# A change to a kernel

A Trainium2 kernel in Tile for eight cores. Each change is traced through the code before it is run; then its result is given, and at the end why.

## The inputs

From the reference program:

~~~python
D_MODEL = 1024
BATCH = 1
SEQ = 1024
DEPTH = 2
N_META = 16
CONV_CH = 512
CONV_K = 31
ATT_HEADS = 8
HEAD_DIM = 64
ATT_WIDTH = ATT_HEADS * HEAD_DIM
IDX_HEADS = 8
IDX_DIM = 64
TOPK_MAX = 256
Q_BLOCK = 128
ROPE_THETA = 10000.0
AB_SPLIT_WIDTHS = (CONV_CH, CONV_CH, ATT_WIDTH, ATT_WIDTH, ATT_WIDTH, IDX_HEADS * IDX_DIM, IDX_DIM, IDX_HEADS)
RNN_WIDTH = 1280
RNN_BLOCKS = 10
RNN_BLOCK_W = RNN_WIDTH // RNN_BLOCKS
RNN_CONV_K = 4
RG_C = 8.0
N_GROUPS = 4
EXPERTS_PER_GROUP = 8
N_EXPERTS = N_GROUPS * EXPERTS_PER_GROUP
TOP_K_INNER = 2
D_EXPERT = 512
EXPERT_BLOCK = 128
LN_EPS = 1e-5
DN_ALPHA = (2 * DEPTH) ** 0.25
DN_BETA = (8 * DEPTH) ** -0.25
N_EVEN = (DEPTH + 1) // 2
N_ODD = DEPTH // 2
kernel_name = 'hybrid_conv_dsa_rglru_hmoe'
~~~

The reference program's inputs, by name, type and shape, before any split over the cores:

~~~text
x: bfloat16 [1, 1024, 1024]
meta_tokens: bfloat16 [16, 1024]
ab_w_in: bfloat16 [1, 1024, 3144]
ab_conv_w: bfloat16 [1, 31, 512]
ab_conv_b: bfloat16 [1, 512]
ab_ln_g: bfloat16 [1, 512]
ab_ln_b: bfloat16 [1, 512]
ab_w_out: bfloat16 [1, 1024, 1024]
c_w_in: bfloat16 [1, 1024, 2560]
c_conv_w: bfloat16 [1, 4, 1280]
c_conv_b: bfloat16 [1, 1280]
c_gate_a_w: bfloat16 [1, 10, 128, 128]
c_gate_a_b: bfloat16 [1, 1280]
c_gate_x_w: bfloat16 [1, 10, 128, 128]
c_gate_x_b: bfloat16 [1, 1280]
c_lambda: bfloat16 [1, 1280]
c_w_out: bfloat16 [1, 1280, 1024]
moe_router_group_w: bfloat16 [2, 1024, 4]
moe_router_group_b: bfloat16 [2, 4]
moe_router_expert_w: bfloat16 [2, 1024, 32]
moe_router_expert_b: bfloat16 [2, 32]
moe_w_gate: bfloat16 [2, 32, 1024, 512]
moe_w_up: bfloat16 [2, 32, 1024, 512]
moe_w_down: bfloat16 [2, 32, 512, 1024]
ln_mix_g: bfloat16 [2, 1024]
ln_mix_b: bfloat16 [2, 1024]
ln_ffn_g: bfloat16 [2, 1024]
ln_ffn_b: bfloat16 [2, 1024]
~~~

## The kernel

This version passes the check below. Parts that the changes do not touch are left out, as marked.

~~~python
import numpy as np
import concourse.bass as bass
from concourse import mybir
from concourse.kernels.custom_comms.mesh import tile_mesh_allgather_device, tile_mesh_alltoall_device
BF = mybir.dt.bfloat16
F = mybir.dt.float32
I32 = mybir.dt.int32
ALU = mybir.AluOpType
ACT = mybir.ActivationFunctionType
AX = mybir.AxisListType
RG = [list(range(8))]
ALPHA = float(4.0 ** 0.25)
NEG = -1.0e30
ES = 12288
def input_shard_spec():
    return {"x": (None, ("core_a", "core_b", "hbm"), None)}
def _consts():
# ... lines 18 to 25 left out
    g = np.concatenate([ident, perm, U, ident * hi, ident * (np.float32(ALPHA) - hi)], axis=1).astype(ml_dtypes.bfloat16)
    small = np.zeros((128, 64), np.float32)
    small[:, 0:8] = 128.0 * np.arange(1, 9)
    small[:, 8:12] = np.arange(4)
    small[:, 12] = p
    small[:, 16:25] = np.arange(9)
    small[:, 26:30] = 128.0 * np.arange(4) + 1
    small[:, 32:48] = np.where(np.arange(16)[None] <= (p % 16)[:, None], 0.0, NEG)
    small[:, 48:64] = 0.5 ** (1 + np.arange(16))
    inv = (10000.0 ** (-2.0 * np.arange(32, dtype=np.float32) / 64)).astype(np.float32)
    rows = []
    for r in range(8):
# ... lines 38 to 41 left out
        rows.append(np.concatenate([np.cos(ang), np.sin(ang) * sg, thr], axis=1))
    return np.ascontiguousarray(g), np.ascontiguousarray(small), np.ascontiguousarray(np.stack(rows), dtype=np.float32)
def kernel(tc, ins, outs):
    nc = tc.nc
    V, S, G, PE, SY = nc.vector, nc.scalar, nc.gpsimd, nc.tensor, nc.sync
# ... lines 47 to 51 left out
    NIT = 15
    import contextlib
    with contextlib.ExitStack() as top:
        pp = top.enter_context(tc.sbuf_pool(name="persist", bufs=1))
        Wbig = pp.tile([128, 4 * ES], BF, name="Wbig")
        Wo = pp.tile([128, 10240], BF, name="Wo")
        cst = pp.tile([128, 640], BF, name="cst")
        identb, permb, Ub = cst[:, 0:128], cst[:, 128:256], cst[:, 256:384]
# ... lines 60 to 64 left out
        small = pp.tile([128, 64], F, name="small")
# ... lines 66 to 79 left out
        wq = Wbig[:, 2 * ES:4 * ES].rearrange("p (c k n) -> p c k n", c=6, k=8)
        w_in = ins["ab_w_in"][0].rearrange("(k p) n -> p k n", p=128)
        def expert_dma(l, j, parts=(0, 1, 2)):
            base = j * ES
            for i in parts:
                load_w(Wbig[:, base + i * 4096: base + (i + 1) * 4096].rearrange("p (k n) -> p k n", k=(8, 8, 4)[i]),
                       ins[("moe_w_gate", "moe_w_up", "moe_w_down")[i]][l, bass.ds(pid + 8 * j, 1)].rearrange("o (k p) n -> p (o k) n", p=128))
# ... lines 87 to 93 left out
        def ln_rows(wp, ps, hb, y=None):
            if y is None:
# ... lines 96 to 104 left out
            V.scalar_tensor_tensor(out=y, in0=ps[:, 0:1024], scalar=mv[:, 0:1], in1=lg[:, 0], op0=ALU.subtract, op1=ALU.mult)
            for i in range(2):
                V.scalar_tensor_tensor(out=hb[:, i * 512:(i + 1) * 512], in0=y[:, i * 512:(i + 1) * 512], scalar=rsd[:], in1=lg[:, 1, i * 512:(i + 1) * 512], op0=ALU.mult, op1=ALU.add)
        def ln_meta(wp, ps, hb, y):
            q = wp.tile([16, 4], F, name="lnm")
            S.activation(out=y, in_=ps, func=ACT.Identity, accum_out=q[:, 0:1])
            G.tensor_scalar(out=q[:, 1:2], in0=q[:, 0:1], scalar1=-1.0 / 1024, scalar2=None, op0=ALU.mult)
            S.activation(out=hb, in_=y, func=ACT.Square, bias=q[:, 1:2], accum_out=q[:, 2:3])
            G.tensor_scalar(out=q[:, 2:3], in0=q[:, 2:3], scalar1=1.0 / 1024, scalar2=1e-5, op0=ALU.mult, op1=ALU.add)
            G.tensor_tensor(out=q[:, 2:3], in0=q[:, 2:3], in1=mhalf[0:16], op=ALU.pow)
            G.tensor_tensor(out=q[:, 3:4], in0=q[:, 1:2], in1=q[:, 2:3], op=ALU.mult)
            S.activation(out=y, in_=y, func=ACT.Identity, scale=q[:, 2:3], bias=q[:, 3:4])
            G.tensor_tensor(out=y, in0=y, in1=lg[0:16, 0], op=ALU.mult)
            G.tensor_tensor(out=hb, in0=y, in1=lg[0:16, 1], op=ALU.add)
        def hold(dst, src):
            G.tensor_copy(dst, src)
        with contextlib.ExitStack() as st:
            m0 = st.enter_context(tc.sbuf_pool(name="m0", bufs=1))
# ... lines 123 to 131 stand in the diff
            rt = m0.tile([128, 289], F, name="rt")
            rtq = m0.tile([128, 288], F, name="rtq")
            cwr = m0.tile([34, 512], BF, name="cwr")
            SY.dma_start(out=xo[:], in_=ins["x"][0])
            SY.dma_start(out=wk[:, :, 64:136], in_=w_in[:, :, 3072:3144])
            S.dma_start(out=cst[:], in_=gtab[:, :])
            S.dma_start(out=xm[:], in_=ins["meta_tokens"][:, :])
            S.dma_start(out=rt[:], in_=rtab[bass.ds(pid, 1)].rearrange("o p n -> p (o n)"))
            S.dma_start(out=cwr[0:31, :], in_=ins["ab_conv_w"][0])
            for i, nm in enumerate(("ab_conv_b", "ab_ln_g", "ab_ln_b")):
                S.dma_start(out=cwr[31 + i:32 + i, :], in_=ins[nm][0:1, :])
# ... lines 143 to 145 left out
            io1152 = Wbig[:, 22224:24304].bitcast(F)
            G.iota(io1152, pattern=[[1, 1040]], base=0, channel_multiplier=0, allow_small_or_imprecise_dtypes=True)
            G.iota(io16[:], pattern=[[1, 640]], base=1, channel_multiplier=0, allow_small_or_imprecise_dtypes=True)
            cbias = m0.tile([128, 1040], BF, name="cbias")
            V.memset(onec[:], 1.0)
            V.memset(onesb[:], 1.0)
            KV = Wbig[:, 21072:22224]
            kTm = m0.tile([128, 5, 16], BF, name="kTm")
            vm = m0.tile([16, 512], BF, name="vm")
            qT = m0.tile([128, 4, 144], BF, name="qT")
            qiT = m0.tile([128, 4, 128], BF, name="qiT")
            wif = m0.tile([128, 8], F, name="wif")
            cw = m0.tile([128, 4, 204], BF, name="cw")
            ah = m0.tile([128, 4, 30], BF, name="ah")
            KVa = m0.tile([128, 8, 1152], BF, name="KVa")
            aha = m0.tile([128, 9, 120], BF, name="aha")
            cat = m0.tile([128, 8, 144], BF, name="cat")
            xT = hT
            tp = mit()[:].bitcast(BF).rearrange("p (a b) -> p a b", a=8)
            for k in range(8):
                PE.transpose(tp[:, k], xo[:, k * 128:(k + 1) * 128], identb)
            V.tensor_copy(xT[:, :, 0:128], tp)
            tp = mit()[:].bitcast(BF).rearrange("p (a b) -> p a b", a=8)
            for k in range(8):
                PE.transpose(tp[:, k, 0:16], xm[:, k * 128:(k + 1) * 128], identb[0:16, 0:16])
            V.tensor_copy(xT[:, :, 128:144], tp[:, :, 0:16])
            V.tensor_copy(wk[:, :, 0:64], wk[:, :, 64:128])
            G.tensor_scalar(out=rtq[:], in0=rt[:, 0:288], scalar1=0.125, scalar2=None, op0=ALU.mult)
            DG = Wbig[:, 0:15872].rearrange("p (t k n) -> p t k n", t=4, k=31)
            cwt = mit()[:].bitcast(BF)
            for t in range(4):
                PE.transpose(cwt[:, t * 34:(t + 1) * 34], cwr[:, t * 128:(t + 1) * 128], identb[0:34, 0:34])
            cwb = m0.tile([128, 4, 34], BF, name="cwb")
            cvf = m0.tile([128, 4, 3], F, name="cvf")
# ... lines 180 to 182 left out
            V.tensor_copy(cwh[:], cwb[:, :, 0:31])
            V.tensor_copy(cvf[:, :, 1:3], cwb[:, :, 32:34])
            V.tensor_copy(cvf[:, :, 0:1], cw3[:, :, 31:32])
            def diag_pool(t):
                G.tensor_tensor(out=DG[:, t], in0=identb.unsqueeze(1).to_broadcast([128, 31, 128]),
                                in1=cwb[:, t, 0:31].unsqueeze(2).to_broadcast([128, 31, 128]), op=ALU.mult)
            def diag_dve(t):
                for k in range(31):
# ... lines 191 to 204 stand in the diff
                V.tensor_tensor(out=t2[:, 0:n], in0=r3, in1=sinb, op=ALU.mult)
                for eng, dst, lo, hi in adds:
                    eng.tensor_tensor(out=dst, in0=t1[:, 0:n, lo:hi], in1=t2[:, 0:n, lo:hi], op=ALU.add)
            def proj(ps, lhs_of, n):
                for i in range(n):
                    for k in range(8):
                        PE.matmul(ps[:, i * 144:(i + 1) * 144], lhsT=lhs_of(i, k), rhs=xT[:, k, :], start=(k == 0), stop=(k == 7))
            def wcol(c, half):
                return lambda i, k: wq[:, c, k, (half * 2 + i) * 128:(half * 2 + i + 1) * 128]
            ps = sct()
            proj(ps, lambda i, k: wk[:, k, 0:128], 1)
            rope(ps, 1, rt, [(V, KV[:, 512:640].unsqueeze(1), 0, 128), (V, kTm[:, 4:5, :], 128, 144)])
            for half in range(2):
                ps = sct()
                proj(ps, wcol(0, half), 2)
                rope(ps, 2, rt, [(V, KV[:, half * 256:(half + 1) * 256].rearrange("p (t n) -> p t n", t=2), 0, 128),
                                 (V, kTm[:, half * 2:half * 2 + 2, :], 128, 144)])
            pv = mit()
            for k in range(8):
# ... lines 224 to 230 stand in the diff
                load_w(wq[:, c], w_in[:, :, offs[c]:offs[c] + 512])
# ... lines 232 to 238 stand in the diff
            V.tensor_scalar(out=wif[:], in0=pw[:, 0:8], scalar1=float(8 ** -0.5 * 64 ** -0.5), scalar2=None, op0=ALU.mult)
# ... lines 240 to 246 stand in the diff
            pv = mit()
            for k in range(8):
                PE.matmul(pv[0:16, :], lhsT=xT[:, k, 128:144], rhs=wq[:, 1, k, :], start=(k == 0), stop=(k == 7))
            S.copy(vm[:], pv[0:16, :])
            SY.dma_start(out=small[:], in_=stab[:, :])
            for l in range(2):
                S.dma_start(out=wr[:, l, :, 0:4], in_=ins["moe_router_group_w"][l].rearrange("(k p) n -> p k n", p=128))
                S.dma_start(out=wr[:, l, :, 4:36], in_=ins["moe_router_expert_w"][l].rearrange("(k p) n -> p k n", p=128))
# ... lines 255 to 304 stand in the diff
                sg = wp.tile([128, 2, 144], F, name="sg")
                S.activation(out=sg[:], in_=pg[:, 0:288].rearrange("p (t n) -> p t n", t=2), func=ACT.Tanh, scale=0.5)
                proj(pa, wcol(4, half), 2)
                p3 = pa[:, 0:288].rearrange("p (t n) -> p t n", t=2)
                for d0, s0, n in ((30, 0, 128), (188, 128, 16)):
                    V.scalar_tensor_tensor(out=cw[:, half * 2:half * 2 + 2, d0:d0 + n], in0=sg[:, :, s0:s0 + n], scalar=1.0, in1=p3[:, :, s0:s0 + n], op0=ALU.add, op1=ALU.mult)
            G.memset(cw[:, :, 158:188], 0.0)
            G.tensor_copy(ah[:], cw[:, :, 128:158])
            tile_mesh_allgather_device(tc, aha[:, 1:9, :], ah[:].rearrange("p t n -> p (t n)"), "R p f -> S p R f", replica_groups=RG)
            G.tensor_copy(aha[:, 0, :].rearrange("p (t n) -> p t n", t=4), cw[:, :, 174:204])
            G.tensor_copy(cw[:, :, 0:30], aha[:, bass.ds(pid, 1), :].rearrange("p o (t n) -> p (o t) n", t=4))
# ... lines 316 to 323 stand in the diff
            G.memset(of[:], 1.0 / 512)
            pcs = []
            for i in range(2):
                pc = mit()
                pcs.append(pc)
                for t in (2 * i, 2 * i + 1):
                    for k in range(31):
                        PE.matmul(pc[:, (t % 2) * 174:(t % 2 + 1) * 174], lhsT=DG[:, t, k], rhs=cw[:, t, k:k + 174], start=(k == 0), stop=(k == 30))
            expert_dma(0, 0)
            zr = Wo[:, 8192:9216]
            G.memset(zr, 0.0)
# ... lines 335 to 343 stand in the diff
                    PE.matmul(pm[:, 0:174], lhsT=of[:], rhs=yc[:, t], start=(t == 0), stop=(t == 3))
                mn = m0.tile([128, 174], F, name="mn")
                S.copy(mn[:], pm[:, 0:174])
                G.tensor_tensor(out=yc[:], in0=yc[:], in1=mn[:].unsqueeze(1).to_broadcast([128, 4, 174]), op=ALU.subtract)
                G.tensor_tensor(out=sq[:], in0=yc[:], in1=yc[:], op=ALU.mult)
            def conv_out():
                pm2 = mit()
                for t in range(4):
                    PE.matmul(pm2[:, 0:174], lhsT=of[:], rhs=sq[:, t], start=(t == 0), stop=(t == 3))
                rs = m0.tile([128, 174], F, name="mn2")[:]
                S.activation(out=rs, in_=pm2[:, 0:174], func=ACT.Identity, bias=eps[:])
                r0 = rt[:, 0:174]
                r1 = rtq[:, 0:174]
                V.tensor_scalar(out=r1.bitcast(I32), in0=rs.bitcast(I32), scalar1=1, scalar2=None, op0=ALU.logical_shift_right)
                V.tensor_scalar(out=r0.bitcast(I32), in0=r1.bitcast(I32), scalar1=-1, scalar2=0x5f3759df, op0=ALU.mult, op1=ALU.add)
                for _ in range(4):
                    G.tensor_tensor(out=r1, in0=r0, in1=r0, op=ALU.mult)
                    G.tensor_tensor(out=r1, in0=r1, in1=rs, op=ALU.mult)
                    G.tensor_scalar(out=r1, in0=r1, scalar1=-0.5, scalar2=1.5, op0=ALU.mult, op1=ALU.add)
                    G.tensor_tensor(out=r0, in0=r0, in1=r1, op=ALU.mult)
# ... lines 364 to 369 stand in the diff
                    G.tensor_tensor(out=cat[:, 0:4, d0:d0 + n], in0=sq[:, :, s0:s0 + n], in1=yc[:, :, s0:s0 + n], op=ALU.add)
            mskb = m0.tile([128, 1040], BF, name="mskb")
            lo_t = m0.tile([128, 1], F, name="lo_t")
            rng = m0.tile([128, 1], F, name="rng")
            Rt = m0.tile([128, 16], F, name="Rt")
            mid = m0.tile([128, 1], F, name="mid")
            mm = m0.tile([128, 1], F, name="mm")
# ... lines 377 to 379 left out
            V.tensor_reduce(out=lo_t[:], in_=acc[:], axis=AX.X, op=ALU.min)
            V.tensor_reduce(out=rng[:], in_=acc[:], axis=AX.X, op=ALU.max)
            V.tensor_tensor(out=rng[:], in0=rng[:], in1=lo_t[:], op=ALU.subtract)
            V.tensor_scalar(out=Rt[:], in0=small[:, 48:64], scalar1=rng[:], scalar2=None, op0=ALU.mult)
            V.tensor_tensor(out=mid[:], in0=lo_t[:], in1=Rt[:, 0:1], op=ALU.add)
            V.tensor_tensor(out=acc[:], in0=acc[:], in1=cbias[:], op=ALU.add)
            junk = Wbig[:, 20032:20560]
            junk2 = Wbig[:, 20560:21072]
            for it in range(NIT):
# ... lines 389 to 444 stand in the diff
            V.tensor_copy(cat[:, 4:8, 0:128], tpa[:, 0:4])
# ... lines 446 to 454 stand in the diff
                    PE.matmul(pom[0:16, c * 512:(c + 1) * 512], lhsT=cat[:, k, 128:144], rhs=wov[:, k, c * 512:(c + 1) * 512], start=False, stop=(k == 7))
            ln_rows(m0, po, pay[:, 0:1024], acc[:, 0:1024])
            ln_meta(m0, pom[0:16, 0:1024], payM[:, 0:1024], Wo[0:16, 8192:10240].bitcast(F))
        def make_hT(psp, srcO, srcM):
            if srcO is not None:
                tp = psp.tile([128, 8, 128], BF, name="tph")
                for k in range(8):
                    PE.transpose(tp[:, k], srcO[:, k * 128:(k + 1) * 128], identb)
                V.tensor_copy(hT[:, 0:4, 0:128], tp[:, 0:4])
                S.copy(hT[:, 4:8, 0:128], tp[:, 4:8])
            if srcM is not None:
                tp = psp.tile([128, 8, 128], BF, name="tph")
                for k in range(8):
                    PE.transpose(tp[:, k, 0:16], srcM[:, k * 128:(k + 1) * 128], identb[0:16, 0:16])
                V.tensor_copy(hT[:, :, 128:144], tp[:, :, 0:16])
        def route(wp, psp, l, rows, c0, Gout):
            n = "%d" % rows
            pl = psp.tile([128, 36], F, name="pl")
            for k in range(8):
                PE.matmul(pl[0:rows, :], lhsT=hT[:, k, c0:c0 + rows], rhs=wr[:, l, k, :], start=(k == 0), stop=(k == 7))
# ... lines 475 to 477 left out
            V.tensor_reduce(out=mx[:], in_=L[:, 0:4], axis=AX.X, op=ALU.max)
            tg = wp.tile([rows, 4], F, name="tg" + n)
            V.tensor_scalar(out=tg[:], in0=L[:, 0:4], scalar1=mx[:], scalar2=None, op0=ALU.subtract)
            eg = wp.tile([rows, 4], F, name="eg" + n)
            gp = wp.tile([rows, 1], F, name="gp" + n)
            S.activation(out=eg[:], in_=tg[:], func=ACT.Exp, accum_out=gp[:])
# ... lines 484 to 486 left out
            V.tensor_tensor(out=el[:], in0=L[:, 4:36].rearrange("p (a b) -> p a b", a=4), in1=tg2[:].unsqueeze(2).to_broadcast([rows, 4, 8]), op=ALU.add)
# ... lines 488 to 491 left out
            V.tensor_tensor(out=dd[:], in0=m8[:, 0:1], in1=m8[:, 1:2], op=ALU.subtract)
            gg = wp.tile([rows, 3], F, name="gg" + n)
            S.activation(out=gg[:, 0:1], in_=dd[:], func=ACT.Tanh, scale=0.5)
            V.reciprocal(gp[:], gp[:])
            V.tensor_scalar(out=gp[:], in0=gp[:], scalar1=0.5, scalar2=None, op0=ALU.mult)
            V.tensor_scalar(out=gg[:, 1:2], in0=gg[:, 0:1], scalar1=1.0, scalar2=gp[:], op0=ALU.add, op1=ALU.mult)
            V.scalar_tensor_tensor(out=gg[:, 2:3], in0=gp[:], scalar=2.0, in1=gg[:, 1:2], op0=ALU.mult, op1=ALU.subtract)
            t1 = wp.tile([rows, 32], F, name="rt1" + n)
            t2 = wp.tile([rows, 32], F, name="rt2" + n)
            V.tensor_scalar(out=t1[:], in0=elf, scalar1=m8[:, 0:1], scalar2=gg[:, 1:2], op0=ALU.is_equal, op1=ALU.mult)
            V.tensor_scalar(out=t2[:], in0=elf, scalar1=m8[:, 1:2], scalar2=gg[:, 2:3], op0=ALU.is_equal, op1=ALU.mult)
            V.tensor_tensor(out=t1[:], in0=t1[:], in1=t2[:], op=ALU.add)
            V.tensor_copy(Gout[:, 0:32], t1[:])
            V.tensor_tensor(out=Gout[:, 32:64], in0=t1[:], in1=Gout[:, 0:32], op=ALU.subtract)
# ... lines 506 to 510 left out
        def moe(l, nxt):
# ... lines 512 to 516 left out
            with contextlib.ExitStack() as st:
                mp = st.enter_context(tc.sbuf_pool(name="moe%d" % l, bufs=1))
                wp = st.enter_context(tc.sbuf_pool(name="moew%d" % l, bufs=1))
# ... lines 520 to 533 left out
                G.tensor_copy(aux[:, :, 0:1], smallb[:, 12:13].unsqueeze(1).to_broadcast([128, 9, 1]))
                G.tensor_copy(aux[:, :, 1:2], smallb[:, 16:25].unsqueeze(2))
                if meta:
                    G.memset(Gall[:, 8, :], 0.0)
                with tc.psum_pool(name="r%d" % l, bufs=1) as psp:
# ... lines 539 to 547 left out
                    V.tensor_copy(Gb[:, 0:nt].unsqueeze(3), Gall[:, 0:nt].rearrange("p t (j c) -> p t j c", c=8)[:, :, :, bass.ds(pid, 1)])
# ... lines 549 to 555 left out
                    with nc.allow_low_precision("gate parts: one of four is nonzero"):
                        V.tensor_reduce(out=aux[:, 0:nt, 2:4], in_=Gb[:, 0:nt].rearrange("p t (h e) -> p t h e", h=2), axis=AX.X, op=ALU.add)
# ... lines 558 to 560 left out
                    V.tensor_tensor(out=c8[:], in0=pos[:, :, nt:nt + 1].to_broadcast([128, 4, 8]),
                                    in1=small[:, 0:8].unsqueeze(1).to_broadcast([128, 4, 8]), op=ALU.is_gt)
                    ext = wp.tile([128, 4], F, name="ext")
                    V.tensor_reduce(out=ext[:], in_=c8[:], axis=AX.X, op=ALU.add)
# ... lines 565 to 567 left out
                    V.tensor_tensor(out=xex[:], in0=xin[:], in1=ext[:], op=ALU.subtract)
# ... lines 569 to 572 left out
                    def extra_sel(wx):
                        rel = wx.tile([128, 4], F, name="rel")
                        V.tensor_scalar(out=rel[:], in0=xex[:], scalar1=ict[:], scalar2=-1.0, op0=ALU.subtract, op1=ALU.mult)
# ... lines 576 to 579 left out
                        off = wx.tile([128, 4], F, name="off")
                        V.tensor_scalar(out=off[:], in0=rel[:], scalar1=1.0, scalar2=128.0, op0=ALU.add, op1=ALU.mult)
                        px = wx.tile([128, 4, 9], F, name="px")
                        V.tensor_tensor(out=px[:, :, 0:nt], in0=pos[:, :, 0:nt], in1=off[:].unsqueeze(2).to_broadcast([128, 4, nt]), op=ALU.subtract)
# ... lines 584 to 586 left out
                        V.tensor_tensor(out=qx[:, :, 0:nt], in0=qx[:, :, 0:nt], in1=ind[:].unsqueeze(2).to_broadcast([128, 4, nt]), op=ALU.mult)
                        exf = wx.tile([128, 1], F, name="exf")
                        V.tensor_tensor(out=i1[:], in0=ind[:], in1=small[:, 8:12], op=ALU.mult)
                        V.tensor_reduce(out=exf[:], in_=i1[:], axis=AX.X, op=ALU.add)
                        exi = wx.tile([128, 1], I32, name="exi")
                        V.tensor_scalar(out=exi[:], in0=exf[:], scalar1=float(ES), scalar2=None, op0=ALU.mult)
# ... lines 593 to 598 left out
                    V.tensor_tensor(out=sb_[:, :, 0:nt], in0=pos[:, :, 0:nt], in1=small[:, 26:30].unsqueeze(2).to_broadcast([128, 4, nt]), op=ALU.add)
# ... lines 600 to 602 left out
                    V.tensor_reduce(out=sid[:, 0:nt], in_=sa[:, :, 0:nt].rearrange("p e t -> p t e"), axis=AX.X, op=ALU.add)
# ... lines 604 to 623 left out
                    wu = psp.tile([128, 512], F, name="wu")
                    for _ in range(8):
                        PE.matmul(wu[:], lhsT=identb, rhs=OH[:, 0, 0:512], start=True, stop=True)
                    ti, gate, si = slots(wp, pt, 5, "")
                def gather(dst, ti, b):
                    G.indirect_dma_start(out=dst, out_offset=None, in_=hd[:, :], in_offset=bass.IndirectOffsetOnAxis(ap=ti[:, b:b + 1].bitcast(mybir.dt.uint32), axis=0))
                def scatter(src, si, b):
                    G.indirect_dma_start(out=yd[:, :], out_offset=bass.IndirectOffsetOnAxis(ap=si[:, b:b + 1].bitcast(mybir.dt.uint32), axis=0), in_=src, in_offset=None,
                                         bounds_check=1039, oob_is_err=False)
                def transp(psp, src, dst):
                    tp = psp.tile([128, 8, 128], BF, name="tpx")
                    for k in range(8):
                        PE.transpose(tp[:, k], src[:, k * 128:(k + 1) * 128], identb)
                    V.tensor_copy(dst[:, 0:4], tp[:, 0:4])
                    S.copy(dst[:, 4:8], tp[:, 4:8])
                def ffn_in(psp, xt, ebase, o, nm):
                    ps = psp.tile([128, 4, 128], F, name=nm)
                    for f in range(4):
                        for k in range(8):
                            PE.matmul(ps[:, f], lhsT=Wbig[:, bass.ds(ebase + o + k * 512 + f * 128, 128)], rhs=xt[:, k], start=(k == 0), stop=(k == 7))
# ... lines 644 to 650 left out
                def ffn_out(psp, hb, ebase, gcol, yout):
                    py = psp.tile([128, 1024], F, name="py", bufs=1)
                    for c in range(2):
                        for i in range(4):
                            PE.matmul(py[:, c * 512:(c + 1) * 512], lhsT=hb[:, i], rhs=Wbig[:, bass.ds(ebase + 8192 + i * 1024 + c * 512, 512)], start=(i == 0), stop=(i == 3))
                    S.activation(out=yout[:, 0:512], in_=py[:, 0:512], func=ACT.Copy, scale=gcol)
# ... lines 657 to 661 left out
                with tc.If(nreg > 1):
                    with tc.For_i(1, nreg) as _i:
                        with tc.sbuf_pool(name="lw%d" % l, bufs=1) as wx, tc.psum_pool(name="lp%d" % l, bufs=1) as psp:
# ... lines 665 to 668 left out
                            V.tensor_reduce(out=sid2[:, 0:nt], in_=px2[:, :, 0:nt].rearrange("p e t -> p t e"), axis=AX.X, op=ALU.add)
# ... lines 670 to 678 left out
                            exr2 = PE.value_load(exi2[0:1, 0:1], min_val=0, max_val=3 * ES)
# ... lines 680 to 683 left out
                with tc.sbuf_pool(name="fw%d" % l, bufs=2) as wx, tc.psum_pool(name="f%d" % l, bufs=2) as psp:
                    exr = PE.value_load(exi[0:1, 0:1], min_val=0, max_val=3 * ES)
                    eb = [0, ES, 2 * ES, 3 * ES, exr]
                    transp(psp, xg[:, order[0]], XT[:, order[0]])
                    pg = ffn_in(psp, XT[:, order[0]], eb[order[0]], 0, "pg")
                    for i, b in enumerate(order):
                        nb = order[i + 1] if i < 4 else None
                        if nb is not None:
# ... lines 692 to 694 left out
                        if nb is not None:
# ... lines 696 to 700 left out
                with tc.sbuf_pool(name="l%d" % l, bufs=1) as wx, tc.psum_pool(name="lnp%d" % l, bufs=1) as psp:
# ... lines 702 to 705 left out
                    po = psp.tile([128, 1024], F, name="po")
                    residual(po, 128, pay[:, 0:1024])
# ... lines 708 to 710 left out
                    for c in range(2):
                        for r in range(8):
                            PE.matmul(po[:, c * 512:(c + 1) * 512], lhsT=identb, rhs=RC[:, r, c * 512:(c + 1) * 512], start=False, stop=(r == 7))
                    ln_rows(wx, po, pay[:, 0:1024])
                    if meta:
                        for c in range(2):
                            for r in range(8):
                                PE.matmul(pom[0:16, c * 512:(c + 1) * 512], lhsT=identb[0:16, 0:16], rhs=RM[:, r, c * 512:(c + 1) * 512], start=False, stop=(r == 7))
# ... lines 719 to 721 left out
        cv = Wbig[:, 2 * ES:2 * ES + 20480].rearrange("p (c k n) -> p c k n", c=5, k=8)
        mA = top.enter_context(tc.sbuf_pool(name="mA", bufs=1))
# ... lines 724 to 727 left out
        cvf = mA.tile([128, 10, 6], F, name="cvf1")
# ... lines 729 to 733 left out
        def prep1():
            SY.dma_start(out=cvr[1:5, :], in_=ins["c_conv_w"][0])
            for i, nm in ((0, "c_gate_x_b"), (5, "c_lambda"), (32, "c_conv_b"), (64, "c_gate_a_b")):
                SY.dma_start(out=cvr[i:i + 1, :], in_=ins[nm][0:1, :])
            G.memset(onr[:], 1.0)
            G.memset(qrt[:], 0.25)
            with tc.psum_pool(name="pr1", bufs=1) as psp:
                tp = psp.tile([128, 10, 8], BF, name="tpc")
                for n in range(10):
                    PE.transpose(tp[:, n, 0:6], cvr[0:6, n * 128:(n + 1) * 128], identb[0:6, 0:6])
                V.tensor_copy(cvf[:], tp[:, :, 0:6])
            lam = cvf[:, :, 5]
            S.activation(out=hla[:], in_=lam, func=ACT.Abs)
            S.activation(out=hla[:], in_=hla[:], func=ACT.Exp, scale=-1.0)
            S.activation(out=hla[:], in_=hla[:], func=ACT.Ln, bias=onec[:, 0:1])
# ... lines 749 to 754 left out
        def after0(stage, t):
            if stage == "slots":
                prep1()
            elif stage == "block0":
                SY.dma_start(out=wg2[:, 0], in_=ins["c_gate_a_w"][0].rearrange("n c d -> c n d"))
                SY.dma_start(out=wg2[:, 1], in_=ins["c_gate_x_w"][0].rearrange("n c d -> c n d"))
            elif stage == "block2":
                load_c((2, 3, 4))
            elif stage == "sums":
                hold(cv[0:1, 0:2, 0, 0:1], t[0:1, 0, 0:2].unsqueeze(2))
                load_c((0, 1))
            if stage.startswith("block"):
                i = int(stage[5:])
                for n in (2 * i, 2 * i + 1):
                    for k in range(4):
                        if k % 2:
                            V.tensor_scalar(out=d1[:, n, k], in0=identb, scalar1=cvf[:, n, k + 1:k + 2], scalar2=None, op0=ALU.mult)
                        else:
                            S.activation(out=d1[:, n, k], in_=identb, func=ACT.Copy, scale=cvf[:, n, k + 1:k + 2])
        moe(0, after0)
        def expert_held(j, parts, src):
            base = j * ES
            for i in parts:
                hold(Wbig[0:1, base + i * 4096:base + i * 4096 + 1], src)
            expert_dma(1, j, parts)
        with contextlib.ExitStack() as st:
            m1 = st.enter_context(tc.sbuf_pool(name="m1", bufs=1))
# ... lines 782 to 788 left out
            with tc.psum_pool(name="q1", bufs=2) as psp:
                make_hT(psp, pay[:, 0:1024], payM[:, 0:1024])
                for n0, n1 in ((0, 3), (3, 6), (6, 8), (8, 10)):
                    ps = psp.tile([128, 3, 144], F, name="ps")
# ... lines 793 to 797 left out
                    S.copy(xr[:, n0:n1, 134:150], ps[:, 0:n1 - n0, 128:144])
# ... lines 799 to 809 left out
            hold(Wo[0:1, 0:1], xr[0:1, 0, 0:1])
# ... lines 811 to 821 left out
            with tc.psum_pool(name="q2", bufs=2) as psp, tc.sbuf_pool(name="q2s", bufs=2) as wp:
                for n0, n1 in ((0, 3), (3, 6), (6, 8), (8, 10)):
# ... lines 824 to 836 left out
                    S.activation(out=tr[:, n0:n1], in_=pr[:, 0:m], func=ACT.Tanh, scale=0.5)
                    ti = wp.tile([128, 3, NX], F, name="ti")
                    S.activation(out=ti[:, 0:m], in_=pi[:, 0:m], func=ACT.Tanh, scale=0.5)
                    for n in range(n0, n1):
                        S.activation(out=av[:, n], in_=tr[:, n], func=ACT.Exp, scale=hla[:, n:n + 1], bias=hla[:, n:n + 1])
                    V.scalar_tensor_tensor(out=uv[:, n0:n1], in0=ti[:, 0:m], scalar=1.0, in1=xc[:, n0:n1], op0=ALU.add, op1=ALU.mult)
                    G.tensor_tensor(out=sq[:, n0:n1], in0=av[:, n0:n1], in1=av[:, n0:n1], op=ALU.mult)
                sm = m1.tile([128, 10], F, name="sm")
                V.tensor_reduce(out=sm[:], in_=tr[:, :, 0:128], axis=AX.X, op=ALU.add)
                V.scalar_tensor_tensor(out=sm[:], in0=sm[:], scalar=128.0, in1=hla[:], op0=ALU.add, op1=ALU.mult)
# ... lines 847 to 874 left out
            wov = Wo[:].rearrange("p (k n) -> p k n", k=10)
            with tc.psum_pool(name="wop1", bufs=1) as psp:
                po = psp.tile([128, 1024], F, name="po")
# ... lines 878 to 891 left out
~~~

## The check

Each version is built for the chip and then run in the instruction-level simulator with its race detector on. The run must end, and the outputs must be finite and agree with the reference within bounds. A version can fail by a data race, a semaphore race, a deadlock, NaN or inf, wrong values, a read of memory that it has not written, or a refusal by the build. The simulator fills memory that was never written with NaN and refuses most reads of bytes that still belong to an earlier tile. Tile gives a tile its slot at its first write; tiles of one tag take their slots in the order in which the code first writes them, while other ready work may be reordered; a deadlock over slots is found when the kernel is built.

## Change 1, to the kernel above

~~~diff
--- before.py
+++ after.py
@@ -123,9 +123,11 @@
             wp = st.enter_context(tc.sbuf_pool(name="m0w", bufs=2))
             psp = st.enter_context(tc.psum_pool(name="m0p", bufs=2))
             def sct():
-                return psp.tile([128, 1536], F, name="sc")
+                return psp.tile([128, 1024], F, name="sc")
             def mit():
-                return psp.tile([128, 512], F, name="mi")
+                return psp.tile([128, 512], F, name="mi", bufs=3)
+            def mst():
+                return psp.tile([128, 512], F, name="ms", bufs=1)
             xo = m0.tile([128, 1024], BF, name="xo")
             xm = m0.tile([16, 1024], BF, name="xm")
             wk = m0.tile([128, 8, 136], BF, name="wk")
@@ -191,14 +193,18 @@
                     V.tensor_scalar(out=DG[:, t, k], in0=identb, scalar1=cwh[:, t, k:k + 1], scalar2=None, op0=ALU.mult)
             diag_pool(2)
             diag_dve(0)
+            T12 = m0.tile([128, 1152], F, name="T12")
+            rope_n = [0]
             def rope(ps, n, table, adds):
+                off = (rope_n[0] % 2) * 576
+                rope_n[0] += 1
                 raw = wp.tile([128, 2, 144], BF, name="raw")
                 p3 = ps[:, 0:n * 144].rearrange("p (t n) -> p t n", n=144)
                 r3 = ps[:, 512:512 + n * 144].rearrange("p (t n) -> p t n", n=144)
                 S.copy(raw[:, 0:n], p3)
                 PE.matmul(r3, lhsT=permb, rhs=raw[:, 0:n], start=True, stop=True)
-                t1 = wp.tile([128, 2, 144], F, name="t1")
-                t2 = wp.tile([128, 2, 144], F, name="t2")
+                t1 = T12[:, off:off + 288].rearrange("p (t n) -> p t n", t=2)
+                t2 = T12[:, off + 288:off + 576].rearrange("p (t n) -> p t n", t=2)
                 cosb = table[:, 0:144].unsqueeze(1).to_broadcast([128, n, 144])
                 sinb = table[:, 144:288].unsqueeze(1).to_broadcast([128, n, 144])
                 V.tensor_tensor(out=t1[:, 0:n], in0=p3, in1=cosb, op=ALU.mult)
@@ -224,7 +230,6 @@
                 PE.matmul(pv[:], lhsT=xT[:, k, 0:128], rhs=wq[:, 1, k, :], start=(k == 0), stop=(k == 7))
             S.copy(KV[:, 640:1152], pv[:])
             tile_mesh_allgather_device(tc, KVa[:], KV, "R p f -> S p R f", replica_groups=RG)
-            diag_dve(1)
             G.tensor_copy(wq[0:1, 5, 0, 0:1], KVa[0:1, 0, 0:1])
             G.tensor_copy(wq[0:1, 4, 0, 0:1], KVa[0:1, 0, 0:1])
             for c in (5, 4):
@@ -232,7 +237,7 @@
             for half in range(2):
                 ps = sct()
                 proj(ps, wcol(2, half), 2)
-                rope(ps, 2, rt, [(G, qiT[:, half * 2:half * 2 + 2, :], 0, 128)])
+                rope(ps, 2, rt, [(V, qiT[:, half * 2:half * 2 + 2, :], 0, 128)])
             pw = mit()
             for k in range(8):
                 PE.matmul(pw[:, 0:8], lhsT=xT[:, k, 0:128], rhs=wk[:, k, 128:136], start=(k == 0), stop=(k == 7))
@@ -240,7 +245,7 @@
             for half in range(2):
                 ps = sct()
                 proj(ps, wcol(3, half), 2)
-                rope(ps, 2, rtq, [(G, qT[:, half * 2:half * 2 + 2, :], 0, 144)])
+                rope(ps, 2, rtq, [(V, qT[:, half * 2:half * 2 + 2, :], 0, 144)])
             diag_pool(3)
             G.tensor_scalar(out=cbias[:], in0=io1152[:, 0:1040], scalar1=rt[:, 288:289], scalar2=NEG, op0=ALU.is_gt, op1=ALU.mult)
             G.memset(cbias[:, 1024:1040], 0.0)
@@ -255,50 +260,28 @@
                 S.dma_start(out=brw[:, l, 0:4], in_=ins["moe_router_group_b"][l].partition_broadcast(128))
                 S.dma_start(out=brw[:, l, 4:36], in_=ins["moe_router_expert_b"][l].partition_broadcast(128))
             G.tensor_copy(smallb[:], small[:, 0:32])
-            pms = sct()
+            acc = m0.tile([128, 1040], F, name="acc")
+            pmi = mst()
             for h in range(8):
                 lo = 64 * (h % 2)
-                PE.matmul(pms[0:16, lo * 8 + (h // 2) * 16:lo * 8 + (h // 2 + 1) * 16], lhsT=qT[lo:lo + 64, h // 2, 128:144], rhs=kTm[lo:lo + 64, h // 2, :], start=True, stop=True)
-            sm8 = m0.tile([16, 8, 16], F, name="sm8")
-            for b in range(2):
-                V.tensor_tensor(out=sm8[:, b * 4:b * 4 + 4], in0=pms[0:16, b * 512:b * 512 + 64].rearrange("p (h k) -> p h k", h=4),
-                                in1=small[0:16, 32:48].unsqueeze(1).to_broadcast([16, 4, 16]), op=ALU.add)
-            mx8 = m0.tile([16, 8], F, name="mx8")
-            V.tensor_reduce(out=mx8[:], in_=sm8[:], axis=AX.X, op=ALU.max)
-            V.tensor_tensor(out=sm8[:], in0=sm8[:], in1=mx8[:].unsqueeze(2).to_broadcast([16, 8, 16]), op=ALU.subtract)
-            pm8 = m0.tile([16, 8, 16], BF, name="pm8")
-            S.activation(out=pm8[:], in_=sm8[:], func=ACT.Exp)
-            V.tensor_reduce(out=mx8[:], in_=pm8[:], axis=AX.X, op=ALU.add)
-            V.reciprocal(mx8[:], mx8[:])
-            tpb = mit()[:].bitcast(BF)
-            for h in range(8):
-                PE.transpose(tpb[0:16, h * 16:(h + 1) * 16], pm8[:, h, :], identb[0:16, 0:16])
-            pmT = m0.tile([16, 8, 16], BF, name="pmT")
-            V.tensor_copy(pmT[:], tpb[0:16, 0:128].rearrange("p (h k) -> p h k", h=8))
-            pms = mit()
-            for h in range(8):
-                PE.matmul(pms[0:16, h * 64:(h + 1) * 64], lhsT=pmT[:, (h % 2) * 4 + h // 2, :], rhs=vm[:, h * 64:(h + 1) * 64], start=True, stop=True)
-            om = m0.tile([16, 512], BF, name="om")
-            for b in range(2):
-                V.tensor_tensor(out=om[:].rearrange("p (t b d) -> p b t d", b=2, d=64)[:, b], in0=pms[0:16, 0:512].rearrange("p (t b d) -> p b t d", b=2, d=64)[:, b],
-                                in1=mx8[:, b * 4:b * 4 + 4].unsqueeze(2).to_broadcast([16, 4, 64]), op=ALU.mult)
-            tpa = mit()[:].bitcast(BF)
-            for j in range(4):
-                PE.transpose(tpa[:, j * 16:(j + 1) * 16], om[:, j * 128:(j + 1) * 128], identb[0:16, 0:16])
-            V.tensor_copy(cat[:, 4:8, 128:144], tpa[:, 0:64].rearrange("p (t n) -> p t n", t=4))
-            acc = m0.tile([128, 1040], F, name="acc")
+                PE.matmul(pmi[:, (h // 2 + 4 * (h % 2)) * 16:(h // 2 + 4 * (h % 2)) * 16 + 16], lhsT=qiT[lo:lo + 64, h // 2, :], rhs=kTm[lo:lo + 64, 4, :], start=True, stop=True)
+            rm = m0.tile([128, 8, 16], F, name="rm")
+            S.activation(out=rm[:], in_=pmi[:, 0:128].rearrange("p (h k) -> p h k", h=8), func=ACT.Relu)
+            G.tensor_tensor(out=rm[:].rearrange("p (b t) k -> p t b k", b=2), in0=rm[:].rearrange("p (b t) k -> p t b k", b=2),
+                            in1=wif[:].rearrange("p (t b) -> p t b", b=2).unsqueeze(3).to_broadcast([128, 4, 2, 16]), op=ALU.mult)
+            V.tensor_reduce(out=acc[:, 1024:1040], in_=rm[:].rearrange("p h k -> p k h"), axis=AX.X, op=ALU.add)
             for h in range(8):
                 lo = 64 * (h % 2)
                 ps = sct()
                 for c in range(2):
                     PE.matmul(ps[:, c * 512:(c + 1) * 512], lhsT=qiT[lo:lo + 64, h // 2, :], rhs=KVa[lo:lo + 64, c * 4:(c + 1) * 4, 512:640], start=True, stop=True)
-                PE.matmul(ps[:, 1024:1040], lhsT=qiT[lo:lo + 64, h // 2, :], rhs=kTm[lo:lo + 64, 4, :], start=True, stop=True)
-                r = Wbig[:, 15872 + (h % 2) * 2080:17952 + (h % 2) * 2080].bitcast(F)
-                S.activation(out=r, in_=ps[:, 0:1040], func=ACT.Relu)
+                r = Wbig[:, 15872 + (h % 2) * 2080:17920 + (h % 2) * 2080].bitcast(F)
+                S.activation(out=r, in_=ps[:], func=ACT.Relu)
                 if h == 0:
-                    V.tensor_scalar(out=acc[:], in0=r, scalar1=wif[:, 0:1], scalar2=None, op0=ALU.mult)
+                    V.tensor_scalar(out=acc[:, 0:1024], in0=r, scalar1=wif[:, 0:1], scalar2=None, op0=ALU.mult)
                 else:
-                    V.scalar_tensor_tensor(out=acc[:], in0=r, scalar=wif[:, h:h + 1], in1=acc[:], op0=ALU.mult, op1=ALU.add)
+                    V.scalar_tensor_tensor(out=acc[:, 0:1024], in0=r, scalar=wif[:, h:h + 1], in1=acc[:, 0:1024], op0=ALU.mult, op1=ALU.add)
+            diag_dve(1)
             for half in range(2):
                 pg, pa = mit(), mit()
                 proj(pg, wcol(5, half), 2)
@@ -316,8 +299,9 @@
             G.tensor_copy(Wo[0:1, 0:1], cw[0:1, 0, 0:1])
             load_w(Wo[:, 0:8192].rearrange("p (k n) -> p k n", k=8), ins["ab_w_out"][0].rearrange("(k p) n -> p k n", p=128))
             load_ln("ln_mix_g", "ln_mix_b", 0)
-            expert_dma(0, 2)
-            expert_dma(0, 3)
+            for j in (2, 3):
+                hold(Wbig[0:1, j * ES:(j + 1) * ES].rearrange("p (a b) -> p a b", a=3)[:, :, 0:1], cw[0:1, 0, 0:3].unsqueeze(2))
+                expert_dma(0, j)
             yc = m0.tile([128, 4, 174], F, name="yc")
             sq = m0.tile([128, 4, 174], F, name="sq")
             of = m0.tile([128, 128], F, name="of")
@@ -335,9 +319,8 @@
             for l in range(2):
                 SY.dma_start(out=yds[l][0:1024, :].rearrange("(s p) f -> p s f", p=128), in_=zr.unsqueeze(1).to_broadcast([128, 8, 1024]))
                 SY.dma_start(out=yds[l][1024:1040, :], in_=zr[0:16, :])
-            def conv_evict():
-                for t in range(4):
-                    S.activation(out=yc[:, t], in_=pcs[t // 2][:, (t % 2) * 174:(t % 2 + 1) * 174], func=ACT.Identity, bias=cvf[:, t, 0:1])
+            def conv_evict(t):
+                S.activation(out=yc[:, t], in_=pcs[t // 2][:, (t % 2) * 174:(t % 2 + 1) * 174], func=ACT.Identity, bias=cvf[:, t, 0:1])
             def conv_mean():
                 pm = mit()
                 for t in range(4):
@@ -364,6 +347,7 @@
                 G.tensor_tensor(out=yc[:], in0=yc[:], in1=r0.unsqueeze(1).to_broadcast([128, 4, 174]), op=ALU.mult)
                 for t in range(4):
                     G.tensor_scalar(out=yc[:, t], in0=yc[:, t], scalar1=cvf[:, t, 1:2], scalar2=cvf[:, t, 2:3], op0=ALU.mult, op1=ALU.add)
+            def conv_silu():
                 S.activation(out=sq[:], in_=yc[:], func=ACT.Tanh)
                 G.tensor_tensor(out=sq[:], in0=sq[:], in1=yc[:], op=ALU.mult)
                 for d0, s0, n in ((0, 0, 128), (128, 158, 16)):
@@ -389,56 +373,113 @@
                 last = it == NIT - 1
                 S.activation(out=junk2, in_=acc[:, 0:512], func=ACT.Sign, scale=-1.0, bias=mid[:], accum_out=scn[:])
                 V.tensor_scalar(out=junk, in0=acc[:, 512:1040], scalar1=mid[:], scalar2=0.0, op0=ALU.is_ge, op1=ALU.add, accum_out=cnt[:])
+                if 3 <= it <= 6:
+                    conv_evict(it - 3)
+                elif it == 7:
+                    conv_mean()
+                elif it == 10:
+                    conv_out()
                 V.tensor_tensor(out=mm[:], in0=mid[:], in1=Rt[:, it:it + 1] if last else Rt[:, it + 1:it + 2], op=ALU.subtract)
                 V.scalar_tensor_tensor(out=flg[:], in0=cnt[:], scalar=2.0, in1=scn[:], op0=ALU.mult, op1=ALU.is_ge)
                 V.scalar_tensor_tensor(out=mid[:], in0=flg[:], scalar=Rt[:, it:it + 1], in1=mm[:], op0=ALU.mult, op1=ALU.add)
+                if it == NIT - 5:
+                    G.tensor_copy(cbias[:, 0:1], mid[:])
+                    wu = mit()
+                    for _ in range(12):
+                        PE.matmul(wu[:], lhsT=identb, rhs=cbias[:, 0:512], start=True, stop=True)
             V.tensor_scalar(out=mskb[:], in0=acc[:], scalar1=mid[:], scalar2=NEG, op0=ALU.is_lt, op1=ALU.mult)
             expert_dma(0, 1)
-            conv_evict()
+            conv_silu()
+            def meta_queries():
+                pms = sct()
+                for h in range(8):
+                    lo = 64 * (h % 2)
+                    PE.matmul(pms[0:16, lo * 8 + (h // 2) * 16:lo * 8 + (h // 2 + 1) * 16], lhsT=qT[lo:lo + 64, h // 2, 128:144], rhs=kTm[lo:lo + 64, h // 2, :], start=True, stop=True)
+                sm8 = m0.tile([16, 8, 16], F, name="sm8")
+                for b in range(2):
+                    V.tensor_tensor(out=sm8[:, b * 4:b * 4 + 4], in0=pms[0:16, b * 512:b * 512 + 64].rearrange("p (h k) -> p h k", h=4),
+                                    in1=small[0:16, 32:48].unsqueeze(1).to_broadcast([16, 4, 16]), op=ALU.add)
+                mx8 = m0.tile([16, 8], F, name="mx8")
+                V.tensor_reduce(out=mx8[:], in_=sm8[:], axis=AX.X, op=ALU.max)
+                V.tensor_tensor(out=sm8[:], in0=sm8[:], in1=mx8[:].unsqueeze(2).to_broadcast([16, 8, 16]), op=ALU.subtract)
+                pm8 = m0.tile([16, 8, 16], BF, name="pm8")
+                S.activation(out=pm8[:], in_=sm8[:], func=ACT.Exp)
+                V.tensor_reduce(out=mx8[:], in_=pm8[:], axis=AX.X, op=ALU.add)
+                V.reciprocal(mx8[:], mx8[:])
+                tpb = mit()[:].bitcast(BF)
+                for h in range(8):
+                    PE.transpose(tpb[0:16, h * 16:(h + 1) * 16], pm8[:, h, :], identb[0:16, 0:16])
+                pmT = m0.tile([16, 8, 16], BF, name="pmT")
+                V.tensor_copy(pmT[:], tpb[0:16, 0:128].rearrange("p (h k) -> p h k", h=8))
+                pms = mit()
+                for h in range(8):
+                    PE.matmul(pms[0:16, h * 64:(h + 1) * 64], lhsT=pmT[:, (h % 2) * 4 + h // 2, :], rhs=vm[:, h * 64:(h + 1) * 64], start=True, stop=True)
+                om = m0.tile([16, 512], BF, name="om")
+                for b in range(2):
+                    V.tensor_tensor(out=om[:].rearrange("p (t b d) -> p b t d", b=2, d=64)[:, b], in0=pms[0:16, 0:512].rearrange("p (t b d) -> p b t d", b=2, d=64)[:, b],
+                                    in1=mx8[:, b * 4:b * 4 + 4].unsqueeze(2).to_broadcast([16, 4, 64]), op=ALU.mult)
+                tpa = mit()[:].bitcast(BF)
+                for j in range(4):
+                    PE.transpose(tpa[:, j * 16:(j + 1) * 16], om[:, j * 128:(j + 1) * 128], identb[0:16, 0:16])
+                V.tensor_copy(cat[:, 4:8, 128:144], tpa[:, 0:64].rearrange("p (t n) -> p t n", t=4))
             oown = m0.tile([128, 512], BF, name="oown")
+            pmt = mst()
+            for h in range(8):
+                lo = 64 * (h % 2)
+                o = (h // 2 + 4 * (h % 2)) * 16
+                PE.matmul(pmt[:, o:o + 16], lhsT=qT[lo:lo + 64, h // 2, 0:128], rhs=kTm[lo:lo + 64, h // 2, :], start=True, stop=True)
+            mneg = m0.tile([128, 8, 16], F, name="mneg")
+            mmin = m0.tile([128, 8], F, name="mmin")
+            V.scalar_tensor_tensor(out=mneg[:], in0=pmt[:, 0:128].rearrange("p (h k) -> p h k", h=8), scalar=-1.0, in1=mskb[:, 1024:1040].unsqueeze(1).to_broadcast([128, 8, 16]), op0=ALU.mult, op1=ALU.subtract)
+            V.tensor_reduce(out=mmin[:], in_=mneg[:], axis=AX.X, op=ALU.min)
+            nmx = m0.tile([128, 8], F, name="nmx")
+            sm = m0.tile([128, 8], F, name="sm")
+            pso = mit()
             def qk(h):
                 lo = 64 * (h % 2)
                 ps = sct()
-                lhs = qT[lo:lo + 64, h // 2, 0:128]
                 for c in range(2):
-                    PE.matmul(ps[:, c * 512:(c + 1) * 512], lhsT=lhs, rhs=KVa[lo:lo + 64, c * 4:(c + 1) * 4, (h // 2) * 128:(h // 2 + 1) * 128], start=True, stop=False)
-                PE.matmul(ps[:, 1024:1040], lhsT=lhs, rhs=kTm[lo:lo + 64, h // 2, :], start=True, stop=False)
-                for c0, c1 in ((0, 512), (512, 1024), (1024, 1040)):
-                    PE.matmul(ps[:, c0:c1], lhsT=identb, rhs=mskb[:, c0:c1], start=False, stop=True)
+                    PE.matmul(ps[:, c * 512:(c + 1) * 512], lhsT=qT[lo:lo + 64, h // 2, 0:128], rhs=KVa[lo:lo + 64, c * 4:(c + 1) * 4, (h // 2) * 128:(h // 2 + 1) * 128], start=True, stop=True)
                 return ps
-            def smax(ps):
-                nmx = wp.tile([128, 1], F, name="nmx")
-                V.tensor_reduce(out=nmx[:], in_=ps[:, 0:1040], axis=AX.X, op=ALU.max, negate=True)
+            def smax(h, ps):
+                nm = (acc, T12)[h % 2]
+                hh = h // 2 + 4 * (h % 2)
+                G.tensor_copy(nm[:, 1024:1040], mneg[:, hh])
+                V.tensor_tensor_reduce(out=nm[:, 0:1024], in0=ps[:], in1=mskb[:, 0:1024], scale=-1.0, scalar=mmin[:, hh:hh + 1], op0=ALU.add, op1=ALU.min, accum_out=nmx[:, h:h + 1])
                 pb = wp.tile([128, 1040], BF, name="pb")
-                sm = wp.tile([128, 1], F, name="sm")
-                S.activation(out=pb[:], in_=ps[:, 0:1040], func=ACT.Exp, bias=nmx[:], accum_out=sm[:])
-                V.reciprocal(sm[:], sm[:])
-                return pb, sm
-            def pvo(h, ps, pb, sm):
+                S.activation(out=pb[:], in_=nm[:, 0:1040], func=ACT.Exp, scale=-1.0, bias=nmx[:, h:h + 1], accum_out=sm[:, h:h + 1])
+                return pb
+            def transpose_p(h, pb):
                 pT = wp.tile([128, 9, 128], BF, name="pT")
                 tpa = mit()[:].bitcast(BF).rearrange("p (a b) -> p a b", a=8)
                 for j in range(8):
                     PE.transpose(tpa[:, j], pb[:, j * 128:(j + 1) * 128], identb)
-                tpb = ps[:, 1152:1216].bitcast(BF)
+                tpb = pmt[:, 128 + (h % 2) * 64:192 + (h % 2) * 64].bitcast(BF)
                 PE.transpose(tpb[0:16, :], pb[:, 1024:1040], identb)
-                V.tensor_copy(pT[:, 0:6], tpa[:, 0:6])
-                S.copy(pT[:, 6:8], tpa[:, 6:8])
+                V.tensor_copy(pT[:, 0:5], tpa[:, 0:5])
+                S.copy(pT[:, 5:8], tpa[:, 5:8])
                 S.copy(pT[0:16, 8], tpb[0:16, :])
-                po = ps[:, 1280:1344]
+                return pT
+            def pv(h, pT):
+                po = pso[:, h * 64:(h + 1) * 64]
                 for j in range(8):
                     PE.matmul(po, lhsT=pT[:, j], rhs=KVa[:, j, 640 + h * 64:640 + (h + 1) * 64], start=(j == 0), stop=False)
                 PE.matmul(po, lhsT=pT[0:16, 8], rhs=vm[:, h * 64:(h + 1) * 64], start=False, stop=True)
-                V.tensor_scalar(out=oown[:, h * 64:(h + 1) * 64], in0=po, scalar1=sm[:], scalar2=None, op0=ALU.mult)
-            cur = qk(0)
+            cur = [qk(0), qk(1)]
+            prev = None
             for h in range(8):
-                pb, sm = smax(cur)
-                nxt_ = qk(h + 1) if h < 7 else None
-                pvo(h, cur, pb, sm)
-                if h == 0:
-                    conv_mean()
+                pb = smax(h, cur[h % 2])
+                if h < 6:
+                    cur[h % 2] = qk(h + 2)
+                pT = transpose_p(h, pb)
+                if prev is not None:
+                    pv(h - 1, prev)
+                prev = pT
                 if h == 3:
-                    conv_out()
-                cur = nxt_
+                    meta_queries()
+            pv(7, prev)
+            V.reciprocal(sm[:], sm[:])
+            V.tensor_tensor(out=oown[:].rearrange("p (h d) -> p h d", h=8), in0=pso[:].rearrange("p (h d) -> p h d", h=8), in1=sm[:].unsqueeze(2).to_broadcast([128, 8, 64]), op=ALU.mult)
             tpa = mit()[:].bitcast(BF).rearrange("p (a b) -> p a b", a=8)
             for j in range(4):
                 PE.transpose(tpa[:, j], oown[:, j * 128:(j + 1) * 128], identb)
@@ -446,9 +487,10 @@
             wov = Wo[:, 0:8192].rearrange("p (k n) -> p k n", k=8)
             po, pom = sct(), sct()
             residual(po, 128, xo[:])
-            for c in range(2):
-                for k in range(8):
-                    PE.matmul(po[:, c * 512:(c + 1) * 512], lhsT=cat[:, k, 0:128], rhs=wov[:, k, c * 512:(c + 1) * 512], start=False, stop=(k == 7))
+            for k0 in (0, 4):
+                for c in range(2):
+                    for k in range(k0, k0 + 4):
+                        PE.matmul(po[:, c * 512:(c + 1) * 512], lhsT=cat[:, k, 0:128], rhs=wov[:, k, c * 512:(c + 1) * 512], start=False, stop=(k == 7))
             residual(pom, 16, xm[:])
             for c in range(2):
                 for k in range(8):
~~~

### Trace

1. The diff, hunk by hunk.
- Pools: `sc` shrinks from 1536 to 1024 floats, `mi` gets `bufs=3`, and a new tag `ms` of one bank has `bufs=1`.
- Rope: `t1`, `t2` move from `wp` tiles into two halves of one tile `T12` [128,1152] F.
- KV: `diag_dve(1)` leaves this place.
- The two query ropes: the adds move from G to V.
- Index scores: the meta-query block leaves. `pmi` in `ms`, `rm`, and `acc[:, 1024:1040]` are new; the loop covers 1024 columns; `diag_dve(1)` follows it.
- Expert loads 2 and 3: a `hold` precedes each.
- Convolution: `conv_evict(t)` goes one tile at a time; `conv_silu` is split off.
- Bisection: conv steps at it 3 to 7 and 10, and warm-up matmuls at it 10.
- Attention: `meta_queries`, `pmt` in `ms`, `mneg`, `mmin`, `nmx`, `sm`, `pso`, a `tensor_tensor_reduce`, deferred `pv`.
- Output projection: k is split 0-3, 4-7.

2. PSUM space. `sc` is 4096 B, two banks, times 2 slots is 4 banks. `mi` is 3 banks and `ms` is 1. The sum is 8 of 8 banks. The old form was 3 x 2 + 2 = 8. It fits.

3. SBUF growth. `T12` takes 4608 B; the departed `t1`, `t2` took 2 tags x 2 slots x 1152 B = 4608 B. `rm` and `mneg` add 512 B each, and the small statistics add a few tens of bytes while the `wp` copies of `nmx`, `sm` go. Growth is about 1 KiB; the total cannot be formed because declarations are left out.

4. Rope halves. Trip 0 uses columns 0:288 and 288:576, trip 1 uses 576:864 and 864:1152, trip 2 returns to 0. `rope` writes `t1[:, 0:n]` and `t2[:, 0:n]` before the adds read them. Reuse on trip 2 is a tracked hazard on one tile. With V adding, all writers and readers are on V and Tile supplies the waits. `ps[:, 512:512+n*144]` ends at 800, inside 1024.

5. `pmi`. The loop is
`PE.matmul(pmi[:, (h // 2 + 4 * (h % 2)) * 16:...+ 16], lhsT=qiT[lo:lo + 64, h // 2, :], rhs=kTm[lo:lo + 64, 4, :], start=True, stop=True)` with `lo = 64 * (h % 2)`.
h=0: operands on partitions 0-63, columns 0:16. h=1: operands on 64-127, columns 64:80. h=2: 0-63, columns 16:32. h=7: 64-127, columns 112:128. All eight outputs lie in floats 0 to 127, that is bytes 0 to 511 of one 2 KiB bank, on all 128 partitions.
Question: can h=0 and h=1 be in the array together? The row tile follows the start partition of the SBUF operands, so h=0 is row tile 0 and h=1 is row tile 64. The Trainium skill's tensor engine page states that matmuls in distinct row groups run concurrently, starting about 4 ns apart. Completion in program order does not keep their PSUM writes from overlapping in time.

6. What orders these two writers? Both are on the PE queue, so no semaphore wait is generated between them: Tile gives two TensorE instructions queue order only, which is not enough across row tiles. The Trainium skill's PSUM page states that different row tiles cannot access the same bank at the same time, that software must synchronise them, and that such pairs into one bank x quadrant raise the collision at four or more fp32 columns per matmul. Here each writes 16 columns. No instruction stands between the two matmuls. The suspicion does not close.

7. Comparison with the removed block as a test of the reading. The old meta scores wrote `pms[0:16, lo * 8 + (h // 2) * 16:...]`: lo=64 gives offset 512, the next bank. Even and odd heads therefore wrote separate banks, and the reader looped `b * 512`. The moved `meta_queries` keeps that offset. The old index loop put each head's 16 meta columns in its own `sct()` tile, so consecutive heads used different banks. `pmi` drops this separation.

8. `pmt` repeats the pattern. `o = (h // 2 + 4 * (h % 2)) * 16`, with `qT[lo:lo + 64, ...]` and `kTm[lo:lo + 64, ...]`: h=0 at 0:16 from row tile 0, h=1 at 64:80 from row tile 64, same bank, same quadrants. The later transposes into `pmt[:, 128 + (h % 2) * 64:...]` contract over 128 partitions, occupy all rows and add no row-tile pair.

9. Score and `qk` loops. h=0 and h=1 write separate `sc` slots, so their banks differ; h=2 reuses slot 0 after the reader's release. `pso`: every `pv(h)` uses operands starting at partition 0, eight matmuls of 128 rows and one of 16, in one group; the next group's `start=True` clears bits only after the former has finished adding. That is sound.

10. `mi` slots. The two `pcs` tiles hold two slots until it=6, and `conv_mean` at it=7 has a slot. In attention `pso` is first written in `pv(0)`, after the transposes of heads 0 and 1, and holds one slot; two remain for `tpa` and for `meta_queries`, whose tiles are read promptly. No cycle appears.

11. Softmax arithmetic. `mneg` is -(score + mask). The reduce call, read as -(ps + mask) with a running minimum from `mmin`, gives `nmx` = -max; `Exp` with `scale=-1.0` and that bias gives exp(s - max). `nm[:, 1024:1040]` is written by G and 0:1024 by V before S reads 0:1040. `in0` is the only PSUM tensor. The Trainium skill does not say how this instruction orders its scale.

12. Index meta scores. `pmi` slot t + 4b matches head 2t + b; `wif` viewed `(t b)` matches `rm` viewed `(b t)`; the reduction over heads fills `acc[:, 1024:1040]` before the range reductions. Values agree where no collision occurs.

13. Remaining places. The `hold` on `Wbig` has shapes [1,3,1] on both sides and orders the loads after the gate result. `wu` reads `cbias`, written long before; `cbias[:, 0:1]` changes only after the mask was added to `acc`. `diag_dve(1)` writes `DG[:, 1]` before the convolution reads it. The k split keeps each column's accumulation in order.

14. Weighing. Slots, shapes and sums close. The open place is first met at `pmi`: adjacent PE matmuls from row tiles 0 and 64 write one bank with nothing ordering them, on every schedule that keeps the heads in code order, and `pmt` does it again. The forecast is a reported PSUM bank conflict, with a build objection to the new reduce call as a lesser possibility.

Verdict before the run: it fails with a data race (chance of passing: 10 in 100).

### Result

The version failed with a data race.

~~~text
concourse.bass_interp.WorkerRaceCondition: Worker process crashed during simulation: 1 (exit code 1), 2 (exit code 1), 3 (exit code 1), 4 (exit code 1), 5 (exit code 1), 6 (exit code 1), 7 (exit code 1), 8 (exit code 1)
Worker 1 raised bass_rust.PsumBankConflict: PSUM bank conflict (core 0): PE WRITE(ms_443) and the earlier PE WRITE(ms_443) both use PSUM bank 7, partitions 0-31, and nothing orders them: the earlier instruction is PE instruction #310 and engine PE is only synchronized with PE instructions through #268. PSUM collision: two Tensor Engine matmuls from different row tiles (stationary operands at SBUF partitions 0 and 64, tiling mode 64x128) write the same PSUM bank quadrant (partitions 0-127 and 0-127) without ordering. The PE array runs different row tiles of one tiling mode concurrently; on trn2 [cut]
Prior Instruction I-444 :  PE Matmult out=[dt.float32@ms_443_set:[[512, 128], [1, 16]]] in=[dt.bfloat16@kTm_155_set+64:[[80, 64], [1, 16]], dt.bfloat16@qiT_158_set:[[512, 64], [1, 128]]] start_tensor_calc=True stop_tensor_calc=True tile_size=(64, 128) tile_position=(0, 0) ldweights=False  layer=timed_kernel
Current Instruction I-445 :  PE Matmult out=[dt.float32@ms_443_set+64:[[512, 128], [1, 16]]] in=[dt.bfloat16@kTm_155_set+5184:[[80, 64], [1, 16]], dt.bfloat16@qiT_158_set+32768:[[512, 64], [1, 128]]] start_tensor_calc=True stop_tensor_calc=True tile_size=(64, 128) tile_position=(64, 0) ldweights=False  layer=timed_kernel
Prior Instruction Traceback:
File "kernel.py", line 267, in kernel
PE.matmul(pmi[:, (h // 2 + 4 * (h % 2)) * 16:(h // 2 + 4 * (h % 2)) * 16 + 16], lhsT=qiT[lo:lo + 64, h // 2, :], rhs=kTm[lo:lo + 64, 4, :], start=True, stop=True)
~~~

## Trying a fix

Steps 5 to 8 found this: I-444 (h=0, row tile 0) and I-445 (h=1, row tile 64) write `ms_443`, bank 7, unordered. Step 8's `pmt` repeats it. Both score sets move to two-bank `sct()` tiles with odd heads at float 512; `pmt` keeps its transposes.

~~~diff
--- before.py
+++ after.py
@@ -262,10 +262,11 @@
             G.tensor_copy(smallb[:], small[:, 0:32])
             acc = m0.tile([128, 1040], F, name="acc")
-            pmi = mst()
+            pmi = sct()
             for h in range(8):
                 lo = 64 * (h % 2)
-                PE.matmul(pmi[:, (h // 2 + 4 * (h % 2)) * 16:(h // 2 + 4 * (h % 2)) * 16 + 16], lhsT=qiT[lo:lo + 64, h // 2, :], rhs=kTm[lo:lo + 64, 4, :], start=True, stop=True)
+                PE.matmul(pmi[:, lo * 8 + (h // 2) * 16:lo * 8 + (h // 2 + 1) * 16], lhsT=qiT[lo:lo + 64, h // 2, :], rhs=kTm[lo:lo + 64, 4, :], start=True, stop=True)
             rm = m0.tile([128, 8, 16], F, name="rm")
-            S.activation(out=rm[:], in_=pmi[:, 0:128].rearrange("p (h k) -> p h k", h=8), func=ACT.Relu)
+            for b in range(2):
+                S.activation(out=rm[:, b * 4:b * 4 + 4], in_=pmi[:, b * 512:b * 512 + 64].rearrange("p (h k) -> p h k", h=4), func=ACT.Relu)
             G.tensor_tensor(out=rm[:].rearrange("p (b t) k -> p t b k", b=2), in0=rm[:].rearrange("p (b t) k -> p t b k", b=2),
                             in1=wif[:].rearrange("p (t b) -> p t b", b=2).unsqueeze(3).to_broadcast([128, 4, 2, 16]), op=ALU.mult)
@@ -425,11 +426,13 @@
             oown = m0.tile([128, 512], BF, name="oown")
             pmt = mst()
+            pmq = sct()
             for h in range(8):
                 lo = 64 * (h % 2)
-                o = (h // 2 + 4 * (h % 2)) * 16
-                PE.matmul(pmt[:, o:o + 16], lhsT=qT[lo:lo + 64, h // 2, 0:128], rhs=kTm[lo:lo + 64, h // 2, :], start=True, stop=True)
+                o = lo * 8 + (h // 2) * 16
+                PE.matmul(pmq[:, o:o + 16], lhsT=qT[lo:lo + 64, h // 2, 0:128], rhs=kTm[lo:lo + 64, h // 2, :], start=True, stop=True)
             mneg = m0.tile([128, 8, 16], F, name="mneg")
             mmin = m0.tile([128, 8], F, name="mmin")
-            V.scalar_tensor_tensor(out=mneg[:], in0=pmt[:, 0:128].rearrange("p (h k) -> p h k", h=8), scalar=-1.0, in1=mskb[:, 1024:1040].unsqueeze(1).to_broadcast([128, 8, 16]), op0=ALU.mult, op1=ALU.subtract)
+            for b in range(2):
+                V.scalar_tensor_tensor(out=mneg[:, b * 4:b * 4 + 4], in0=pmq[:, b * 512:b * 512 + 64].rearrange("p (h k) -> p h k", h=4), scalar=-1.0, in1=mskb[:, 1024:1040].unsqueeze(1).to_broadcast([128, 4, 16]), op0=ALU.mult, op1=ALU.subtract)
             V.tensor_reduce(out=mmin[:], in_=mneg[:], axis=AX.X, op=ALU.min)
             nmx = m0.tile([128, 8], F, name="nmx")
~~~

Each bank now takes scores from one row tile, and a later `sc` tile waits for the readers of `pmi` or `pmq`. PSUM stays at 4 + 3 + 1 = 8 banks, and both short-lived tiles are read before more slots are needed. Head order in `rm` and `mneg` is unchanged. The run stopped before attention, so `tensor_tensor_reduce` and the `sc` tile of `meta_queries` remain untried; passing is still likelier than not. Chance of passing: 74 in 100.

The patched version passed the check.

The pass confirms the cause, and that `tensor_tensor_reduce` and the `sc` tile of `meta_queries` hold in the simulator; the patched version was not run on a chip. The patch cures the fault at both sites: no bank holds scores from two row tiles at once. It gives up the one-bank score tiles and their single reads, and index heads and `qk` now share the `sc` slots with them. Neither site was tested alone.

## Why change 1 failed

The rule is on the Trainium skill's PSUM page: different row tiles may not write one bank at once, and software must order them. That page measures error 1004 on trn2 for such pairs from four fp32 columns per matmul; these write 16, so the same error is to be expected on a chip. Before the change, each index head had its own `sct()` tile, and attention put each head's meta scores in its own `ps`.

The trace in hindsight. The forecast was right. Steps 5 and 6 decided it. Step 9's finding on `pso` holds: the `pv` groups run one after another and all start at partition 0. Two sentences are loose, without effect on the forecast. In step 10 the first `pcs` tile is last read at it=4, so its slot can be released before it=6. In step 13 `wu` also reads column 0 of `cbias`, which the copy of `mid` has just written. Step 8's second site, `pmt`, is the same fault; it was not reached in the failing run, and the patched version mends it too. The pass settles for the simulator the doubt left in step 11 on `tensor_tensor_reduce`. It bears out the `mi` slots of step 10 as well, which the patch leaves as they were. Step 10 did not count the `sc` slot that `meta_queries` takes while `cur` holds two; `smax(4)` can run first and free one. Step 3 formed no SBUF total, because declarations are left out; the pass shows that the tiles fit.

To carry over. When small matmuls of one tiling mode whose operands start at different partitions, such as 0 and 64 for alternating heads, are packed into the same quadrants of one PSUM tile, check that each row tile has its own bank or that something beyond PE queue order separates their writes, because queue order alone does not.
